# A change to a kernel

A Trainium2 kernel in raw Bass. Each change is traced through the code before it is run; then its result is given, and at the end why.

## The inputs

From the reference program:

~~~python
D_MODEL = 1024
BATCH = 1
SEQ = 256
DEPTH = 2
N_META = 16
EXPAND = 2
D_INNER = EXPAND * D_MODEL
BLOCK = 128
ROPE_THETA = 10000.0
EPS = 1e-6
NEG_INF = -1e30
MLA_HEADS = 8
MLA_Q_RANK = 384
MLA_KV_RANK = 256
MLA_NOPE = 128
MLA_ROPE = 64
MLA_QK = MLA_NOPE + MLA_ROPE
MLA_V = 128
MLA_WIDTH = MLA_HEADS * MLA_V
SWA_HEADS = 8
SWA_KV_HEADS = 2
SWA_REP = SWA_HEADS // SWA_KV_HEADS
SWA_HEAD_DIM = 128
SWA_WINDOW = 128
SWA_WIDTH = SWA_HEADS * SWA_HEAD_DIM
SWA_KV_WIDTH = SWA_KV_HEADS * SWA_HEAD_DIM
LRU_WIDTH = D_INNER
LRU_BLOCKS = 16
LRU_BLOCK_DIM = LRU_WIDTH // LRU_BLOCKS
LRU_C = 8.0
CONV_WIDTH = 4
CONV_PAD_LEFT = 2
CONV_PAD_RIGHT = 1
EVEN_SPLITS = (MLA_Q_RANK, MLA_KV_RANK, MLA_ROPE, SWA_WIDTH, SWA_KV_WIDTH, SWA_KV_WIDTH, D_INNER)
EVEN_IN = MLA_Q_RANK + MLA_KV_RANK + MLA_ROPE + SWA_WIDTH + 2 * SWA_KV_WIDTH + D_INNER
ODD_SPLITS = (LRU_WIDTH, D_INNER)
ODD_IN = LRU_WIDTH + D_INNER
N_EVEN = (DEPTH + 1) // 2
N_ODD = DEPTH // 2
CHUNK = 64
def setup_inputs(seed=0):
    out = dict(first_inputs(seed))
    for name, value in second_inputs(seed + 1).items():
        if name != "x":
            out[name + "_2"] = value
    return out
def setup_inputs(seed=0):
    import zlib
    import numpy as np
    out = dict(_drawn_inputs(seed))
    spreads = {}
    factors = {'norm_g': 7.154,
     'mla_g_q_lat': 8.0,
     'mla_g_kv_lat': 8.0,
     'mla_g_qn': 8.0,
     'mla_g_kn': 8.0,
     'swa_g_qn': 8.0,
     'swa_g_kn': 8.0,
     'swa_sink': 8.0,
     'lru_b_a': 64.0,
     'lru_b_x': 62.419,
     'lb_logits_2': 200.0,
     'hgrn_norm_2': 200.0,
     'lru_conv_b': 8.0,
     'ffn1_norm_2': 8.0,
     'ffn1_w_gate_2': 7.73,
     'ffn1_w_up_2': 7.203,
     'ffn1_w_down_2': 7.214,
     'mix_norm_2': 36.601,
     'pool_w_2': 5.001,
     'pool_scale_2': 51.553,
     'w_pool_proj_2': 4.983,
     'ffn2_norm_2': 8.0,
     'ffn2_w_gate_2': 7.696,
     'ffn2_w_up_2': 7.245,
     'ffn2_w_down_2': 7.247,
     'w_hgrn_proj_2': 3.05}
    for name, (base, spread) in spreads.items():
        noise = np.random.default_rng([zlib.crc32(name.encode()), seed]).standard_normal(out[name].shape)
        drawn = base * np.exp(spread * noise) if base else spread * noise
        out[name] = jnp.asarray(drawn.astype(out[name].dtype))
    for name, factor in factors.items():
        out[name] = (out[name] * factor).astype(out[name].dtype)
    return out
~~~

## The kernel

This version passes the check below. Parts that the changes do not touch are left out, as marked.

~~~python
from contextlib import ExitStack, contextmanager
import numpy as np
import concourse.bass as bass
from concourse import mybir
F32 = mybir.dt.float32
F32R = mybir.dt.float32r
U32 = mybir.dt.uint32
ALU = mybir.AluOpType
ACT = mybir.ActivationFunctionType
AX_X = mybir.AxisListType.X
P = 128
D = 1024
# ... lines 13 to 15 left out
T1 = N_META + SEQ
T2 = SEQ
EPS = 1e-6
LAYERS = 2
NEVER = -1e30
RING = 6
RAW = 3
LEAD = 4
FIRST = 2
SLAB = 8 * P
FF = 2816 // P
FFN_SLABS = 3 * FF
HEADS = 4
HD = HEADS * T2
LEVELS = (1, 2, 4, 8, 16, 32, 64, 128)
M_F, M_I, M_Q, M_U, M_OG, M_G, M_PW, M_MIX = 0, 4, 8, 12, 16, 20, 32, 37
MIX_SLABS = M_MIX + 2 * DC
LAYER_SLABS = 2 * FFN_SLABS + MIX_SLABS + 1
# ... lines 34 to 44 stand in the diff
    return (0, 8, 20, 32)[g]
def o_gate(g):
    return (4, 12, 24, 36)[g]
def o_out(g):
    return (16, 28)[g]
O_SLABS = 56
LRU_SLABS = 8
WHOLE_SLABS = LRU_SLABS + 8
WHOLE = 4
O_RING = O_SLABS - WHOLE_SLABS
def odd_source():
    ring, lru, out = [0] * O_RING, [], []
    for g in range(GROUPS):
        for r in range(4):
            ring[o_u(g) + r] = (0, 10, 20, 34)[g] + r
# ... lines 60 to 71 left out
def odd_place(kind, n, q=0):
# ... lines 73 to 77 left out
NH = 8
# ... lines 79 to 93 left out
class Count:
    def __init__(self, eng, sem):
        self.eng, self.sem, self.base, self.k = eng, sem, 0, 0
# ... lines 97 to 99 left out
    def wait(self):
        self.eng.wait_ge(self.sem, self.base + self.k)
    def step(self, ins):
        self.up(ins)
        self.wait()
# ... lines 105 to 113 left out
def program(nc, stream, x0, cols, rope, mats, band, levels, inv_count, out):
    slabs = stream.shape[0]
    ncols = cols.shape[1]
    with ExitStack() as ctx:
        def sb(name, shape, dt=F32):
            return ctx.enter_context(nc.sbuf_tensor(name, shape, dt))
        def sem(name):
            return ctx.enter_context(nc.semaphore(name))
        PS = ctx.enter_context(nc.psum_tensor("PS", [P, 8, 512], F32))
# ... lines 123 to 127 left out
        YH = sb("YH", [P, 16, T1], F32R)
        YL = sb("YL", [P, 16, T1], F32R)
        zH, zL = YH[:, 0:DC, :], YL[:, 0:DC, :]
        cH, cL = YH[:, DC:DC + 5, :], YL[:, DC:DC + 5, :]
# ... lines 132 to 136 left out
        C = sb("C", [P, ncols])
# ... lines 138 to 142 left out
        qscale = sb("qscale", [P, 2 * NH, 3])
        gain = sb("gain", [P, 1])
        fixed = sb("fixed", [P, 1])
        eps_col = fixed[:, 0:1]
# ... lines 147 to 149 left out
        work = sb("work", [P, 22464])
# ... lines 151 to 163 left out
        QS, KS, G = part(NH, T1), part(2, T1), part(16, T1)
# ... lines 165 to 167 left out
        XG, RT = part(2, 2, T1), part(2, T1)
        TAB = part(4, T1)
        swap64, swap128 = part(P), part(P)
        cf = G[:, 0:5, :]
        csq = zf
        usq = [zf[:, 3 * b:3 * b + 3, :] for b in range(2)]
        UR = zf[:, 6:8, :]
# ... lines 175 to 197 left out
        nH, nL = YH[:, DC:2 * DC, :], YL[:, DC:2 * DC, :]
        dH, dL = YH[:, 0:4, 0:T2], YL[:, 0:4, 0:T2]
        pH, pL = YH[:, 4:8, 0:T2], YL[:, 4:8, 0:T2]
        M = fz
        landed = [sem(f"landed{i}") for i in range(RAW)]
        hi_ready, lo_ready, w_used = sem("hi_ready"), sem("lo_ready"), sem("w_used")
        x_loaded, p_loaded, c_loaded, x_ready = sem("x_loaded"), sem("p_loaded"), sem("c_loaded"), sem("x_ready")
        consts, warm_ready, zeroed = sem("consts"), sem("warm_ready"), sem("zeroed")
        diag_ready, spread_done = sem("diag_ready"), sem("spread_done")
        sq_ready, ssq_ready, ms_ready, root_ready = sem("sq_ready"), sem("ssq_ready"), sem("ms_ready"), sem("root_ready")
        zf_ready, zhi_ready, zlo_ready = sem("zf_ready"), sem("zhi_ready"), sem("zlo_ready")
        sg_ready = sem("sg_ready")
        hf_ready, hhi_ready, hlo_ready = sem("hf_ready"), sem("hhi_ready"), sem("hlo_ready")
        dve_step, act_step, pool_step = sem("dve_step"), sem("act_step"), sem("pool_step")
        lb_d, lb_a = sem("lb_d"), sem("lb_a")
# ... lines 213 to 219 stand in the diff
        ga_tanh, gate_ready, mr_ready, sink_done, s_done, nb_ready, e_done, p_ready = sem("ga_tanh"), sem("gate_ready"), sem("mr_ready"), sem("sink_done"), sem("s_done"), sem("nb_ready"), sem("e_done"), sem("p_ready")
        t_done, pt_ready, pv_done = sem("t_done"), sem("pt_ready"), sem("pv_done")
        y_ready, yhi_ready, ylo_ready = sem("y_ready"), sem("yhi_ready"), sem("ylo_ready")
        sp_d, sp_a = sem("sp_d"), sem("sp_a")
        whole_landed, whole_used = [sem(f"whole_landed{i}") for i in range(WHOLE)], sem("whole_used")
        tap_done, xc_ready, lru_done, lru_out = sem("tap_done"), sem("xc_ready"), sem("lru_done"), sem("lru_out")
        gs_ready, gp_ready, li_ready, la_ready, tau_ready, sw_ready = sem("gs_ready"), sem("gp_ready"), sem("li_ready"), sem("la_ready"), sem("tau_ready"), sem("sw_ready")
        oy_ready, oyhi_ready, oylo_ready = sem("oy_ready"), sem("oyhi_ready"), sem("oylo_ready")
        fsig_ready, logsig_ready, mixf_ready = sem("fsig_ready"), sem("logsig_ready"), sem("mixf_ready")
        ksig_ready, ps_ready, ex_ready = sem("ksig_ready"), sem("ps_ready"), sem("ex_ready")
        m_ready, lv_done, a_ready = sem("m_ready"), sem("lv_done"), sem("a_ready")
        d_ready, dhi_ready, dlo_ready = sem("d_ready"), sem("dhi_ready"), sem("dlo_ready")
        phi_ready, plo_ready = sem("phi_ready"), sem("plo_ready")
        o_done, osq_ready, oss_done, odiag_ready, ospread_done, oms_ready, oroot_ready = sem("o_done"), sem("osq_ready"), sem("oss_done"), sem("odiag_ready"), sem("ospread_done"), sem("oms_ready"), sem("oroot_ready")
        hg_ready, ghi_ready, glo_ready = sem("hg_ready"), sem("ghi_ready"), sem("glo_ready")
# ... lines 235 to 240 left out
        START2 = Slab(0, 0).at(E_SLABS + O_RING)
# ... lines 242 to 248 left out
        K_MIX = FFN_SLABS
        def ffn_g(f):
            return 2 * f if f < 2 else 5 + 3 * (f - 2)
        def ffn_d(f):
            return 7 + 3 * (f - 1) if f else 4
        def mix_p(m):
            return M_MIX + (2 * m - 1 if m else 0)
        def mix_o(m):
            return M_MIX + min(2 * m + 2, 2 * DC - 1)
        def even(k):
            return Slab(0, 0).at(k)
        def odd(k):
            return Slab(0, 0).at(E_SLABS + k)
        def highs(s):
            return s.n + 1
# ... lines 264 to 273 stand in the diff
        def roots_before(i):
            return sum(kind in KEYS for kind, _ in UNITS[:i])
        def turns_before(i):
            return sum(kind != "mk" for kind, _ in UNITS[:i])
        block = ctx.enter_context(nc.Block())
        @block.sync
        def _(sp):
            sp.dma_start(X[:], x0).then_inc(x_loaded, 16)
            sp.dma_start(ident[:], mats[:, 2, :]).then_inc(p_loaded, 16)
            sp.dma_start(C[:], cols).then_inc(p_loaded, 16)
            for s in range(RAW):
                sp.dma_start(raw[:, s, :], stream[s]).then_inc(landed[s], 16)
            sp.dma_start(TAB[:], rope).then_inc(c_loaded, 16)
            for i, m in enumerate((swap64, swap128)):
                sp.dma_start(m, mats[:, i, :]).then_inc(c_loaded, 16)
            first = -(-(E_SLABS + O_RING) // RAW)
            for n in range(RAW, first * RAW):
                sp.wait_ge(lo_ready, n - RAW + 1)
                source = EVEN_SOURCE[n] if n < E_SLABS else E_SLABS + RING_SOURCE[n - E_SLABS] if n < E_SLABS + O_RING else n + WHOLE_SLABS
# ... lines 293 to 305 left out
        def _(pool):
# ... lines 307 to 310 left out
            pool.memset(qscale[:], 1.0).then_inc(consts, 1)
# ... lines 312 to 318 left out
            pool.memset(fixed[:, 0:1], EPS).then_inc(consts, 1)
            pool.wait_ge(uout_ready, len(UNITS))
            pool.dma_start(MASK, band).then_inc(m_loaded, 16)
            pool.wait_ge(x_ready, 4)
            for i in range(WHOLE_SLABS):
# ... lines 324 to 327 left out
                pool.dma_start(WL[:, i % WHOLE, :], stream[E_SLABS + WHOLE_SOURCE[i]]).then_inc(whole_landed[i % WHOLE], 16)
# ... lines 329 to 337 left out
            for lay in range(LAYERS):
# ... lines 339 to 346 left out
                step.wait()
# ... lines 348 to 361 left out
        def _(act):
            step = Count(act, act_step)
            def split(s):
# ... lines 365 to 367 left out
                act.activation(w_hi[:, s.slot, :], raw[:, s.slot % RAW, :], ACT.Copy).then_inc(hi_ready, 1)
            def norm(v, xr, T, xo):
# ... lines 370 to 376 left out
                act.activation(warm[:, 1:2], warm[:, 0:1], ACT.Sqrt)
                act.wait_ge(ms_ready, v + 1)
                w, n = tiles(T)
                act.activation(rs[0:w, 0:n], rs[0:w, 0:n], ACT.Sqrt).then_inc(root_ready, 1)
            def norm_hi(v, T):
                for c in range(DC):
                    act.wait_ge(zf_ready, v * DC + c + 1)
                    act.activation(zH[:, c, 0:T], zf[:, c, 0:T], ACT.Copy).then_inc(zhi_ready, 1)
            def enter(xr, col, last=False):
# ... lines 386 to 388 left out
                def high(c):
                    act.wait_ge(x_ready, xr + c // 2 + 1)
                    act.activation(zH[:, c, 0:T2], X[:, c, XO:], ACT.Copy, scale=C[:, bass.ds(col + c, 1)]).then_inc(xhi_done, 1)
# ... lines 392 to 399 left out
            def root(e, columns=False):
                act.activation(warm[:, 1:2], warm[:, 0:1], ACT.Sqrt)
                act.wait_ge(xss_done, e + 1)
                last = act.activation(rsb, PS[:, 0, 0:T2], ACT.Sqrt, bias=eps_col, scale=1.0 / D)
                if columns:
                    last = act.activation(rsc, PS[:, 1, 0:2], ACT.Sqrt, bias=eps_col, scale=1.0 / D)
                last.then_inc(xroot_ready, 1)
            def ffn(base, f0, e):
                def turn(g, f, b, d):
# ... lines 409 to 417 left out
                    act.activation(hH[:, b, 0:T2], hf[:, b, :], ACT.Copy).then_inc(hhi_ready, 1)
# ... lines 419 to 425 left out
            def mixer(lay, e):
                base = layer_slab(lay, K_MIX)
                def normed(c):
                    act.wait_ge(zf_ready, (lay + 2) * DC + c + 1)
                    act.activation(nH[:, c, 0:T2], zf[:, c, 0:T2], ACT.Copy).then_inc(zhi_ready, 1)
# ... lines 431 to 434 left out
                def later(k):
# ... lines 436 to 440 left out
                    elif k < M_OG:
                        last = act.activation(u[:, k - M_U, POOL_PAD:], at, ACT.Copy)
                    elif k < M_G:
                        h = k - M_OG
                        hn = lay * C_LAYER + C2 + C_HN + h
                        act.activation(heads(og, h), at, ACT.Copy, scale=C[:, hn:hn + 1])
                        last = act.activation(heads(Ee, h), at, ACT.Tanh, scale=0.5)
                    else:
                        last = act.activation(gt[:, k - M_G, :], at, ACT.Tanh, scale=0.5)
# ... lines 450 to 452 left out
                act.preload_act_table_set("natural_log_exp_and_others")
# ... lines 454 to 458 left out
                step.step(act.activation(Ee[:], Ee[:], ACT.Exp, scale=-1.0))
                act.activation(Lg[:], Ee[:], ACT.Ln, bias=1.0).then_inc(fsig_ready, 1)
# ... lines 461 to 467 left out
                for h in range(4):
                    step.up(act.activation(heads(Pf, h), heads(Lg, h), ACT.Abs, bias=lb[:, 10, lay, h:h + 1]))
                step.wait()
                step.step(act.activation(Pf[:], Pf[:], ACT.Exp, scale=-1.0))
                split(base.at(M_I + 3 + LEAD))
                act.activation(Pf[:], Pf[:], ACT.Ln, bias=1.0).then_inc(mixf_ready, 1)
                for k in range(M_Q, M_U):
                    later(k)
                def exps(j, m):
                    act.wait_ge(ps_ready, lay * 8 + j + 1)
                    ml, mr = tree(M, m)
                    if j:
                        act.wait_ge(lv_done, lay * 9 + j + 1)
                        act.activation(ml, tree(Sf, m)[0], ACT.Exp).then_inc(ex_ready, 1)
                    act.activation(mr, tree(Pf, m)[1], ACT.Exp).then_inc(ex_ready, 1)
# ... lines 483 to 485 left out
                act.activation(Kt[:], Sf[:], ACT.Exp).then_inc(ksig_ready, 1)
# ... lines 487 to 490 left out
                for t in range(2):
                    last = act.activation(V[:, t, :], PS[:, 2 + t, :], ACT.Copy, scale=rsc[:, t:t + 1])
                last.then_inc(v_out, 1)
                for j, m in enumerate(LEVELS):
# ... lines 495 to 498 left out
                    if j == 5:
                        act.wait_ge(d_ready, lay + 1)
                        act.activation(dH[:], wa[:, :, POOL_PAD:], ACT.Copy).then_inc(dhi_ready, 1)
                split(base.at(M_PW + LEAD))
                act.wait_ge(w_used, base.at(M_PW).n + 1)
                for g in range(4):
                    ps = lay * C_LAYER + C2 + C_PS + g
                    last = act.activation(pH[:, g, :], PS[:, 6 + g // 2, (g % 2) * T2:(g % 2 + 1) * T2], ACT.Copy,
                                          scale=C[:, ps:ps + 1])
# ... lines 508 to 512 left out
                act.activation(warm[:, 1:2], warm[:, 0:1], ACT.Sqrt)
                act.wait_ge(oms_ready, lay + 1)
                act.activation(rms[:], rms[:], ACT.Sqrt).then_inc(oroot_ready, 1)
                later(M_G + 14)
                later(M_G + 15)
                act.wait_ge(hg_ready, lay + 1)
                act.activation(dH, zf[:, 4:8, 0:T2], ACT.Copy).then_inc(ghi_ready, 1)
                for m in range(DC):
                    split(base.at(mix_p(m) + LEAD))
                    if m:
                        split(base.at(mix_o(m - 1) + LEAD))
                    act.wait_ge(mf_ready, lay * DC + m + 1)
                    act.activation(hH[:, m % 2, 0:T2], hf[:, m % 2, :], ACT.Copy).then_inc(mhi_ready, 1)
                split(base.at(mix_o(DC - 1) + LEAD))
            def job(s, jobs):
                split(s.at(LEAD))
                act.wait_ge(w_used, s.n + 1)
                for j, dst, rows, width in jobs:
                    act.activation(dst, PS[0:rows, 4 + j % 4, 0:width], ACT.Copy).then_inc(job_out, 1)
# ... lines 532 to 538 stand in the diff
                        act.wait_ge(uout_ready, i - 1)
                if kind == "pe":
                    act.activation(SQPE[0:64], PE_[0:64], ACT.Square)
                    last = act.activation(XG[:, b, 0, :], PE_[:], ACT.Copy, scale=C[:, C_KR:C_KR + 1])
                elif kind == "mk":
                    last = act.activation(usq[b][:, 0:2, :], KN[:, pair, :], ACT.Square)
                elif kind == "mq":
                    act.activation(usq[b][:, 0:2, :], QN[:, pair, :], ACT.Square)
                    act.activation(usq[b][:, 2, :], QR[:, j, :], ACT.Square)
                    last = act.activation(XG[:, b, 0, :], QR[:, j, :], ACT.Copy, scale=C[:, C_QR:C_QR + 1])
                else:
                    src, g = (KS[:, 0:2, :], C_SK) if kind == "sk" else (QS[:, pair, :], C_SQ)
                    act.activation(usq[b][:, 0:2, :], src, ACT.Square)
                    last = act.activation(XG[:, b, :, :], src, ACT.Copy, scale=C[:, g:g + 1])
                last.then_inc(usq_ready, 1)
            def unit_root(i):
# ... lines 555 to 561 stand in the diff
                act.wait_ge(job_out, 5)
# ... lines 563 to 589 stand in the diff
                for i in range(2):
                    job(even(E_V + i), [(J_V + 3 * i + t, VM[0:m, t, 512 * i:512 * i + 512], m, 512) for t, (_, m) in enumerate(ROWS)])
# ... lines 592 to 599 stand in the diff
                        act.wait_ge(t_done, n - 1)
                    for t, (_, m) in enumerate(ROWS):
                        act.wait_ge(nb_ready, 3 * n + t + 1)
                        act.activation(SB[b][0:m, t, 0:T1], PS[0:m, t, 0:T1], ACT.Exp, bias=stat[0:m, b, 1, t:t + 1],
                                       scale=qscale[0:m, n, t:t + 1], accum_out=stat[0:m, b, 2, t:t + 1]).then_inc(e_done, 1)
                    if kind:
                        act.activation(stat[0:96, b, 3, :], stat[0:96, b, 1, :], ACT.Exp,
                                       bias=C[0:96, C_SINK + n - NH:C_SINK + n - NH + 1]).then_inc(sink_done, 1)
                def gate(n):
                    act.wait_ge(w_used, even(E_G + n).n + 1)
                    act.activation(G[:, n, :], PS[:, 7, 0:T1], ACT.Tanh, scale=0.5).then_inc(ga_tanh, 1)
                def take_pt(n):
                    b = n % 2
                    act.wait_ge(t_done, n + 1)
                    if n >= 2:
                        act.wait_ge(pv_done, n - 1)
                    act.activation(PT[b][0:96, 0:2, :], PS[0:96, 3:5, 0:T1], ACT.Copy)
                    act.activation(PT[b][0:80, 2, :], PS[0:80, 5, 0:T1], ACT.Copy).then_inc(pt_ready, 1)
                def high(n):
                    act.wait_ge(y_ready, n + 1)
                    if n == NH:
                        act.wait_ge(w_used, even(E_G + 15).n + 1)
                    act.activation(YH[:, y_slot(n), :], G[:, n, :], ACT.Copy).then_inc(yhi_ready, 1)
                for n in range(2 * NH):
                    split(even(E_G + n + LEAD))
                    exps(n)
                    if n == 3:
                        act.wait_ge(m_loaded, 16)
                        for t in range(3):
                            act.activation(maskR[t], MASK[:, t, :], ACT.Copy)
                        act.activation(identR, ident[:], ACT.Copy).then_inc(mr_ready, 1)
# ... lines 631 to 634 left out
                for k in range(16):
                    split(even(E_O + k + LEAD))
                    if k < NH:
                        high(NH + k)
                    if k == 1:
                        act.wait_ge(sp_d, 1)
                        act.activation(sp[:, 1], sp[:, 0], ACT.Exp, scale=-1.0).then_inc(sp_a, 1)
                        act.wait_ge(lb_d, 1)
                        act.activation(lb[:, 1], lb[:, 0], ACT.Exp).then_inc(lb_a, 1)
                    if k == 3:
                        act.wait_ge(lb_d, 2)
                        act.activation(lb[:, 7], lb[:, 5], ACT.Ln).then_inc(lb_a, 1)
                        act.activation(lb[:, 8], lb[:, 6], ACT.Ln).then_inc(lb_a, 1)
            def odd_layer():
                def tap(g, r):
# ... lines 650 to 656 left out
                    act.activation(XC[:, g % 2, r, :], PS[:, odd_bank("u", n), 0:T1], ACT.Identity, scale=C[:, w:w + 1],
                                   bias=C[:, C_CB + n:C_CB + n + 1]).then_inc(tap_done, 1)
                def gates(g, r):
# ... lines 660 to 662 left out
                    for q in range(4):
                        act.wait_ge(lru_done, 4 * n + q + 1)
                        d = q // 2
                        bias = (C_BX if q % 2 else C_BA) + 16 * d + n
                        dst = (LI if q % 2 else LW)[:, g % 2, 2 * r + d, :]
                        act.activation(dst, PS[:, odd_bank("lru", n, q), 0:T1], ACT.Tanh, scale=0.5,
                                       bias=C[:, bias:bias + 1]).then_inc(lru_out, 1)
                def output_gate(g, r):
# ... lines 671 to 676 left out
                    act.activation(GS[:, r, :], PS[:, odd_bank("gate", n), 0:T2], ACT.Tanh, scale=0.5).then_inc(gs_ready, 1)
                def decay(g, r):
                    k = 4 * g + r
                    act.wait_ge(lru_out, 4 * k + 4)
                    for d in range(2):
                        n = 16 * d + k
                        last = act.activation(LA[:, g % 2, 2 * r + d, :], LW[:, g % 2, 2 * r + d, :], ACT.Exp, scale=sp[:, 1, n:n + 1],
                                              bias=sp[:, 1, n:n + 1])
                    last.then_inc(la_ready, 1)
                def tau(g, r):
                    k = 4 * g + r
                    act.wait_ge(la_ready, k + 1)
                    for d in range(2):
                        n = 16 * d + k
                        lw = LW[:, g % 2, 2 * r + d, :]
                        last = act.activation(lw, lw, ACT.Tanh, scale=sp[:, 3, n:n + 1], bias=sp[:, 3, n:n + 1])
                    last.then_inc(tau_ready, 1)
                def roots(g):
                    act.wait_ge(tau_ready, 4 * g + 4)
                    if g < LAST:
                        act.activation(LW[:, g % 2], LW[:, g % 2], ACT.Sqrt, scale=0.25).then_inc(sw_ready, 1)
                    else:
                        for r in range(4):
                            lw = LW[:, g % 2, 2 * r:2 * r + 2, :]
                            act.activation(lw, lw, ACT.Sqrt, scale=0.25).then_inc(sw_ready, 1)
                def high(g, r):
                    n = 4 * g + r
                    act.wait_ge(oy_ready, n + 1)
                    act.activation(YH[:, 8 + n, 0:T2], GR[:, g % 2, r, :], ACT.Copy).then_inc(oyhi_ready, 1)
# ... lines 706 to 759 left out
        def _(dve):
# ... lines 761 to 765 left out
            def norm(v, xr, T, xo, col):
                dve.wait_ge(ssq_ready, v + 1)
                w, n = tiles(T)
                dve.tensor_scalar(rs[0:w, 0:n], PS[0:w, 6, 0:n], 1.0 / D, EPS, ALU.mult, ALU.add).then_inc(ms_ready, 1)
                dve.wait_ge(root_ready, v + 1)
                step.step(dve.reciprocal(rs[0:w, 0:n], rs[0:w, 0:n]))
# ... lines 772 to 786 left out
            def residual(n, s, scale, j):
# ... lines 788 to 794 left out
                dve.scalar_tensor_tensor(xs, PS[:, j, :].rearrange("p (c t) -> p c t", c=2), scale, xs,
# ... lines 796 to 804 left out
            def enter(e, n, s, scale, col):
# ... lines 806 to 809 left out
                residual(n, s, scale, 0)
                residual(n, s, scale, 1)
                low(0)
                low(1)
                residual(n, s, scale, 2)
                low(2)
                low(3)
                residual(n, s, scale, 3)
# ... lines 818 to 822 left out
            def root(e, columns=False):
                dve.wait_ge(xroot_ready, e + 1)
                if columns:
                    dve.reciprocal(rsc, rsc)
                dve.reciprocal(rsb, rsb).then_inc(rsb_ready, 1)
# ... lines 828 to 852 left out
            def mixer(lay, e, col):
# ... lines 854 to 890 left out
                step.wait()
# ... lines 892 to 940 left out
                step.wait()
# ... lines 942 to 944 left out
                dve.tensor_scalar(rms[:], PS[:, 0, 0:8], 4.0 / P, 4.0 * EPS, ALU.mult, ALU.add).then_inc(oms_ready, 1)
                split(base.at(M_PW + 2 + LEAD))
                dve.wait_ge(oroot_ready, lay + 1)
                step.step(dve.reciprocal(rms[:], rms[:]))
# ... lines 949 to 979 left out
            def middle_parts():
                dve.wait_ge(sp_a, 1)
                step.step(dve.tensor_scalar(sp[:, 2], sp[:, 1], 2.0, None, ALU.add))
                step.step(dve.reciprocal(sp[:, 2], sp[:, 2]))
# ... lines 984 to 994 left out
                step.step(dve.tensor_tensor(lb[:, 2, 0], lb[:, 1, 0], lb[:, 1, 1], ALU.add))
                step.step(dve.reciprocal(lb[:, 2, 1], lb[:, 2, 0]))
                step.up(dve.tensor_tensor(lb[:, 3, 0], lb[:, 1, 0], lb[:, 2, 1], ALU.mult))
                step.step(dve.tensor_tensor(lb[:, 3, 1], lb[:, 1, 1], lb[:, 2, 1], ALU.mult))
                step.step(dve.tensor_tensor(lb[:, 2, 0], lb[:, 3, 0], lb[:, 3, 1], ALU.add))
                step.up(dve.tensor_tensor(lb[:, 4, 0], lb[:, 3, 0], lb[:, 3, 0], ALU.subtract))
                step.step(dve.tensor_tensor(lb[:, 4, 1], lb[:, 2, 0], lb[:, 3, 0], ALU.subtract))
                step.step(dve.tensor_scalar(lb[:, 9], lb[:, 4], -1.0, 1.0, ALU.mult, ALU.add))
                step.up(dve.tensor_scalar(lb[:, 5], lb[:, 4], 1e-18, None, ALU.max))
                dve.tensor_scalar(lb[:, 6], lb[:, 9], 1e-18, None, ALU.max).then_inc(lb_d, 1)
                step.up(dve.tensor_scalar(lb[:, 2], lb[:, 4], 0.0, NEVER, ALU.is_le, ALU.mult))
                step.step(dve.tensor_scalar(lb[:, 3], lb[:, 9], 0.0, NEVER, ALU.is_le, ALU.mult))
            def last_parts():
                dve.wait_ge(lb_a, 3)
                step.up(dve.tensor_tensor(lb[:, 7], lb[:, 7], lb[:, 2], ALU.add))
# ... lines 1010 to 1022 stand in the diff
                def unit(i):
                    kind, j = UNITS[i]
                    b = i % 2
                    dve.wait_ge(uss_done, i + 1)
                    if kind in KEYS:
                        if kind == "mk":
                            dve.scalar_tensor_tensor(RT[:], PS[:, 0:2, 0:T1], 1.0 / 192, SQPE[:, None, :].to_broadcast([P, 2, T1]),
                                                     ALU.mult, ALU.add).then_inc(ums_ready, 1)
                        else:
                            dve.wait_ge(cf_ready, 5)
                            dve.tensor_scalar(RT[:], PS[:, 0:2, 0:T1], 1.0 / 128, EPS, ALU.mult, ALU.add).then_inc(ums_ready, 1)
                    elif kind == "pe":
                        step.step(dve.tensor_scalar(SQPE[:], PS[:, 0, 0:T1], 1.0 / 192, EPS, ALU.mult, ALU.add))
                    else:
                        n = 2 * j if kind == "mq" else NH + 2 * j
                        dve.tensor_copy(qscale[0:96, n:n + 2, 0:2], PS[0:96, 0:2, 0:2])
                        dve.tensor_copy(qscale[0:80, n:n + 2, 2:3], PS[0:80, 0:2, 2:3])
                    if kind in ("pe", "mq"):
                        dve.tensor_tensor(ROT[b][:, 0, :], PS[:, 2, 0:T1], TAB[:, 1, :], ALU.mult).then_inc(us_read, 1)
                        step.up(dve.tensor_tensor(XG[:, b, 0, :], XG[:, b, 0, :], TAB[:, 0, :], ALU.mult))
                    elif kind != "mk":
                        dve.tensor_tensor(ROT[b], PS[:, 2:4, 0:T1], TAB[:, 3:4, :].to_broadcast([P, 2, T1]), ALU.mult).then_inc(us_read, 1)
                        step.up(dve.tensor_tensor(XG[:, b], XG[:, b], TAB[:, 2:3, :].to_broadcast([P, 2, T1]), ALU.mult))
                def finish(i):
                    kind, j = UNITS[i]
# ... lines 1048 to 1054 stand in the diff
                        last = dve.tensor_tensor(KR[64:128, 2 * j + 1, :], PER[64:128, :], UR[64:128, 1, :], ALU.mult)
                    else:
                        if kind not in KEYS:
                            step.wait()
                        dve.wait_ge(us_read, turns_before(i) + 1)
                        if kind in ("pe", "mq"):
                            last = dve.tensor_tensor(PER[:] if kind == "pe" else QR[:, j, :], ROT[b][:, 0, :], XG[:, b, 0, :], ALU.add)
                        elif kind == "sq":
                            last = dve.tensor_tensor(QS[:, pair, :], ROT[b], XG[:, b], ALU.add)
                        else:
                            step.step(dve.tensor_tensor(ROT[b], ROT[b], XG[:, b], ALU.add))
                            last = dve.tensor_tensor(KS[:], ROT[b], UR, ALU.mult)
                    last.then_inc(uout_ready, 1)
                def units_at(p):
                    if p - 1 in UNIT_AT:
                        finish(UNIT_AT.index(p - 1))
                    if p in UNIT_AT:
                        unit(UNIT_AT.index(p))
                for i in range(E_KS):
# ... lines 1074 to 1088 stand in the diff
                split(even(E_VS + LEAD))
                dve.wait_ge(uout_ready, len(UNITS))
                step.up(dve.tensor_scalar(qscale[:, 0:NH], qscale[:, 0:NH], 1.0 / 192, EPS, ALU.mult, ALU.add))
# ... lines 1092 to 1098 stand in the diff
                step.step(dve.tensor_scalar(nq[:], qscale[:, NH:], -1.0, None, ALU.mult))
                def shift(n):
                    b, kind, h = n % 2, n // NH, n % NH
                    for t, (_, m) in enumerate(ROWS):
                        dve.wait_ge(s_done, 3 * n + t + 1)
                        top = stat[0:m, b, 0, t:t + 1]
                        step.step(dve.tensor_reduce(top, PS[0:m, t, 0:T1], AX_X, ALU.max))
                        if kind:
                            last = dve.scalar_tensor_tensor(stat[0:m, b, 1, t:t + 1], top, nq[0:m, h, t:t + 1], nsink[0:m, h:h + 1],
                                                            ALU.mult, ALU.min)
                        else:
                            last = dve.scalar_tensor_tensor(stat[0:m, b, 1, t:t + 1], top, -1.0, qscale[0:m, n, t:t + 1], ALU.mult, ALU.mult)
                        last.then_inc(nb_ready, 1)
                def normalize(n):
                    b, kind, h = n % 2, n // NH, n % NH
# ... lines 1114 to 1117 left out
                    step.up(dve.reciprocal(stat[0:96, b, 0, 0:2], stat[0:96, b, 2, 0:2]))
                    step.step(dve.reciprocal(stat[0:80, b, 0, 2:3], stat[0:80, b, 2, 2:3]))
# ... lines 1120 to 1132 left out
                for n in range(2 * NH):
                    shift(n)
                    split(even(E_G + n + LEAD))
# ... lines 1136 to 1142 left out
                for k in range(16):
                    split(even(E_O + k + LEAD))
# ... lines 1145 to 1152 left out
                for c in range(0, DC, 2):
                    if c < DC - 2:
                        dve.wait_ge(sums_ready, c // 2 + 1)
                    else:
                        dve.wait_ge(w_used, even(E_SLABS - 1).n + 1)
# ... lines 1158 to 1249 left out
        def _(pe):
# ... lines 1251 to 1270 left out
            def from_z(s, to, v=None, T=T2, xo=0):
                pe.wait_ge(lo_ready, s.n + 1)
                for k in range(DC):
                    if v is not None:
                        pe.wait_ge(zlo_ready, v * DC + k + 1)
                    last = mm3(to, s, k, zH[:, k, xo:xo + T], zL[:, k, xo:xo + T], k == 0, k == DC - 1)
                last.then_inc(w_used, 1)
                return last
# ... lines 1279 to 1289 left out
            def job(j, rows=P, width=T1):
                if j >= 4:
                    pe.wait_ge(job_out, j - 3)
                return PS[0:rows, 4 + j % 4, 0:width]
# ... lines 1294 to 1299 left out
            def even_layer():
                for i in range(6):
                    from_z(even(i), job(i), 0 if i == 0 else None, T1)
                for c in range(5):
                    pe.wait_ge(csq_ready, c + 1)
                    last = pe.matmul(PS[:, c // 3, 0:T1], ones[:], csq[:, c, :], start=(c in (0, 3)), stop=(c in (2, 4)))
                    if c in (2, 4):
                        last.then_inc(css_done, 1)
                def unit(i):
                    kind, j = UNITS[i]
                    b = i % 2
                    if i and UNITS[i - 1][0] == "mk":
# ... lines 1312 to 1315 left out
                    if kind in ("mq", "sq"):
                        for a in range(2):
                            for t, (m0, m) in enumerate(ROWS):
                                to = PS[0:m, a, t:t + 1]
                                pe.matmul(to, usq[b][:, a, m0:m0 + m], ones[:, 0:1], start=True, stop=(kind == "sq"))
                                if kind == "mq":
                                    pe.matmul(to, usq[b][:, 2, m0:m0 + m], halves[:, a:a + 1], start=False, stop=True)
                    elif kind in KEYS:
                        for a in range(2):
                            last = pe.matmul(PS[:, a, 0:T1], ones[:], usq[b][:, a, :], start=True, stop=True)
                    else:
                        pe.matmul(PS[:, 0, 0:T1], ones[:], SQPE[:], start=True, stop=True)
                    if kind in ("pe", "mq"):
                        last = pe.matmul(PS[:, 2, 0:T1], swap64, XG[:, b, 0, :], start=True, stop=True)
                    elif kind != "mk":
                        for a in range(2):
                            last = pe.matmul(PS[:, 2 + a, 0:T1], swap128, XG[:, b, a, :], start=True, stop=True)
                    last.then_inc(uss_done, 1)
                def units_at(p):
                    if p in UNIT_AT:
                        unit(UNIT_AT.index(p))
                for i in range(2):
# ... lines 1338 to 1348 stand in the diff
                    pe.wait_ge(lo_ready, s.n + 1)
                    for a in range(4):
                        to = job(J_K + 4 * i + a)
                        for k in range(2):
# ... lines 1353 to 1358 stand in the diff
                    for a in range(2):
                        to = job(J_Q + 2 * i + a)
                        for k in range(3):
                            last = mm3(to, s, 3 * a + k, cH[:, k, :], cL[:, k, :], k == 0, k == 2)
                    last.then_inc(w_used, 1)
                    units_at(E_Q + i)
                for i in range(2):
                    s = even(E_V + i)
                    pe.wait_ge(lo_ready, s.n + 1)
                    for t, (m0, m) in enumerate(ROWS):
                        to = job(J_V + 3 * i + t, m, 512)
                        for k in range(2):
                            last = rows3(to, (cH, cL), 3 + k, m0, m, s, k * 512, 512, k == 0, k == 1)
                    last.then_inc(w_used, 1)
                    units_at(E_V + i)
                for i in range(2):
                    s = even(E_VS + i)
                    pe.wait_ge(lo_ready, s.n + 1)
                    for t, (m0, m) in enumerate(ROWS):
                        to = job(J_VS + t, m, 256)
# ... lines 1379 to 1381 left out
                pe.wait_ge(uout_ready, len(UNITS))
                pe.wait_ge(job_out, J_END)
                def scores(n):
# ... lines 1385 to 1387 left out
                    for t, (m0, m) in enumerate(ROWS):
# ... lines 1389 to 1394 left out
                        else:
                            pe.matmul(to, QS[:, h, m0:m0 + m], KS[:, h // 4, :], start=True, stop=False)
# ... lines 1397 to 1416 left out
                for n in range(2 * NH):
# ... lines 1418 to 1421 left out
                    from_z(even(E_G + n), PS[:, 7, 0:T1], None, T1)
                    turned(n)
                for k in range(16):
                    s = even(E_O + k)
# ... lines 1426 to 1441 left out
            def odd_layer():
# ... lines 1443 to 1470 left out
                for g in range(GROUPS):
                    for r in range(4):
                        from_z(odd(o_u(g) + r), tile("u", 4 * g + r), 1 if g == r == 0 else None, T1)
                    for r in range(4):
# ... lines 1475 to 1482 left out
                        from_z(odd(o_gate(g) + r), tile("gate", n, 0, T2), None, T2, XO)
# ... lines 1484 to 1507 left out
            def ffn(base, f0, e):
                def gate_up(g, f, b):
                    pe.wait_ge(hf_ready, f - 1)
                    from_z(g, PS[:, 4 + b, 0:T2])
                    from_z(g.at(1), PS[:, 6 + b, 0:T2])
# ... lines 1513 to 1658 left out
def _first_slabs(a):
    w = a["even_w_in"][0]
    kpe = w[:, 640:704]
    out = list(_tiles(w[:, 0:640])) + list(_tiles(np.concatenate([kpe, kpe], 1)))
    out += list(_tiles(w[:, 1728:1984])) + list(_tiles(w[:, 704:1728])) + list(_side_by_side(w[:, 1984:2240], 4))
# ... lines 1664 to 1671 left out
    out += list(_tiles(w[:, 2240:4288])) + list(_rows(a["even_w_out"][0]))
    assert len(out) == E_SLABS
# ... lines 1674 to 1676 left out
    out += list(w[0:4])
    for g in range(GROUPS):
# ... lines 1679 to 1681 left out
        if g < LAST:
            out += list(w[4 * g + 4:4 * g + 8])
        if g in OUT_AFTER:
            out += list(wo[4 * OUT_AFTER[g]:4 * OUT_AFTER[g] + 4])
    return out + list(wo[8:16])
# ... lines 1687 to 1692 left out
def _layer_slabs(a, l):
# ... lines 1694 to 1696 left out
    out += list(t[8:12]) + list(_side_by_side(w[:, 1536:2048], 2)) + list(t[4:8]) + list(t[0:4]) + list(t[16:32])
    out.append(_filled(list(a["pool_w_2"][l])))
    out += list(t[32:36])
    pp, hp = a["w_pool_proj_2"][l].reshape(4, P, DC, P), a["w_hgrn_proj_2"][l].reshape(4, P, DC, P)
    mix = [_filled(list(pp[:, :, m]) + list(hp[:, :, m])) for m in range(DC)]
# ... lines 1702 to 1723 left out
def _constants():
# ... lines 1725 to 1739 left out
    bias = np.where(seen, 0.0, NEVER).astype(np.float32)
    band = np.zeros((P, 3, T1), np.float32)
    for t, (m0, m) in enumerate(ROWS):
        band[0:m, t] = bias[m0:m0 + m]
# ... lines 1744 to 1751 left out
def kernel(**inputs):
# ... lines 1753 to 1756 left out
    assert len(slabs) == E_SLABS + O_SLABS
    for l in range(LAYERS):
        slabs += _layer_slabs(a, l)
    while len(slabs) % RAW or len(slabs) < E_SLABS + O_SLABS + LAYERS * LAYER_SLABS + LEAD:
# ... lines 1761 to 1772 left out
~~~

## The check

Each version is built for the chip and then run in the instruction-level simulator with its race detector on. The run must end, and the outputs must be finite and agree with the reference within bounds. A version can fail by a data race, a semaphore race, a deadlock, NaN or inf, wrong values, a read of memory that it has not written, or a refusal by the build. The simulator fills memory that was never written with NaN and refuses most reads of bytes that still belong to an earlier tile.

## Change 1, to the kernel above

~~~diff
--- before.py
+++ after.py
@@ -34,11 +34,13 @@
 POOL_PAD = 16
 MIX_TILES = 28
 EARLY = 5
-E_C, E_PE, E_KS, E_QS, E_K, E_Q, E_V, E_VS, E_G, E_O = 0, 5, 6, 8, 16, 18, 24, 26, 28, 44
+E_C, E_PE, E_KS, E_K, E_Q, E_V, E_VS, E_G, E_O = 0, 5, 6, 10, 18, 24, 26, 28, 44
 E_SLABS = E_O + 16
+def e_qs(i):
+    return 8 + i if i < 2 else 10 + i
 Q_ORDER = (4, 5, 0, 1, 2, 3)
 def even_source():
-    return list(range(E_K)) + [24, 25] + [18 + i for i in Q_ORDER] + [26, 27, 16, 17] + list(range(E_G, E_SLABS))
+    return list(range(10)) + [24, 25] + list(range(10, 16)) + [18 + i for i in Q_ORDER] + [26, 27, 16, 17] + list(range(E_G, E_SLABS))
 GROUPS = 4
 LAST = GROUPS - 1
 def o_u(g):
@@ -213,7 +215,7 @@
         tile_out, v_out = sem("tile_out"), sem("v_out")
         c2_loaded, u2_clear = sem("c2_loaded"), sem("u2_clear")
         job_out, m_loaded = sem("job_out"), sem("m_loaded")
-        csq_ready, css_done, cms_ready, croot_ready = sem("csq_ready"), sem("css_done"), sem("cms_ready"), sem("croot_ready")
+        csq_ready, css_done, croot_ready = sem("csq_ready"), sem("css_done"), sem("croot_ready")
         cf_ready, chi_ready, clo_ready = sem("cf_ready"), sem("chi_ready"), sem("clo_ready")
         usq_ready, uss_done, ums_ready, uroot_ready, uout_ready = sem("usq_ready"), sem("uss_done"), sem("ums_ready"), sem("uroot_ready"), sem("uout_ready")
         us_read, qms_ready, qroot_ready = sem("us_read"), sem("qms_ready"), sem("qroot_ready")
@@ -264,10 +266,12 @@
         RING_SOURCE, WHOLE_SOURCE = odd_source()
         def odd_bank(kind, n, q=0):
             return odd_place(kind, n, q)[0]
-        J_KS, J_QS, J_K, J_Q, J_V, J_VS, J_END = 6, 8, 16, 24, 36, 42, 45
+        J_KS, J_K, J_Q, J_V, J_VS, J_END = 6, 10, 24, 36, 42, 45
+        J_QS = (8, 9) + tuple(range(18, 24))
         EVEN_SOURCE = even_source()
-        UNITS = [("pe", 0), ("sk", 0)] + [(kind, j) for kind in ("sq", "mk", "mq") for j in range(4)]
-        UNIT_AT = (7, 9, 11, 12, 14, 16, 17, 18, 19, 20, 21, 22, 23, 24)
+        UNITS = [("pe", 0), ("sk", 0), ("sq", 0), ("mk", 0), ("mk", 1), ("mk", 2), ("sq", 1), ("mk", 3), ("sq", 2), ("sq", 3)]
+        UNITS += [("mq", j) for j in range(4)]
+        UNIT_AT = (7, 9, 11, 12, 13, 14, 15, 16, 17, 19, 21, 22, 23, 24)
         KEYS = ("sk", "mk")
         def y_slot(n):
             return (n + NH) % (2 * NH)
@@ -532,7 +536,7 @@
             def unit_squares(i):
                 kind, j = UNITS[i]
                 b, pair = i % 2, slice(2 * j, 2 * j + 2)
-                act.wait_ge(job_out, {"pe": 6, "sk": J_QS, "sq": J_QS + 2 * j + 2, "mk": J_K + 2 * j + 2, "mq": J_Q + 2 * j + 6}[kind])
+                act.wait_ge(job_out, {"pe": 6, "sk": J_KS + 2, "sq": J_QS[2 * j + 1] + 1, "mk": J_K + 2 * j + 2, "mq": J_Q + 2 * j + 6}[kind])
                 if i >= 2:
                     act.wait_ge(uss_done, i - 1)
                     if kind != "mk":
@@ -555,7 +559,8 @@
                 if UNITS[i][0] in KEYS:
                     k = roots_before(i)
                     act.wait_ge(ums_ready, k + 1)
-                    act.activation(UR, RT[:], ACT.Sqrt).then_inc(uroot_ready, 1)
+                    step.step(act.activation(UR, RT[:], ACT.Ln))
+                    act.activation(UR, UR, ACT.Exp, scale=-0.5).then_inc(uroot_ready, 1)
             def even_layer():
                 for i in range(5):
                     job(even(i), [(i, cf[:, i, :], P, T1)])
@@ -563,27 +568,32 @@
                 for c in range(5):
                     act.activation(csq[:, c, :], cf[:, c, :], ACT.Square).then_inc(csq_ready, 1)
                 job(even(E_PE), [(5, PE_[:], P, T1)])
-                for i in range(2):
-                    job(even(E_KS + i), [(J_KS + i, KS[:, i, :], P, T1)])
-                act.wait_ge(cms_ready, 2)
-                act.activation(RT[:], RT[:], ACT.Sqrt).then_inc(croot_ready, 1)
+                act.preload_act_table_set("natural_log_exp_and_others")
+                act.wait_ge(css_done, 2)
+                act.activation(RT[:, 0, :], PS[:, 0, 0:T1], ACT.Ln, bias=eps_col, scale=1.0 / 384)
+                step.step(act.activation(RT[:, 1, :], PS[:, 1, 0:T1], ACT.Ln, bias=eps_col, scale=1.0 / 256))
+                act.activation(RT[:], RT[:], ACT.Exp, scale=-0.5).then_inc(croot_ready, 1)
                 def units_at(p):
                     if p + 1 in UNIT_AT:
                         unit_squares(UNIT_AT.index(p + 1))
                     if p in UNIT_AT:
                         unit_root(UNIT_AT.index(p))
-                units_at(E_KS)
-                units_at(E_KS + 1)
-                for i in range(8):
-                    job(even(E_QS + i), [(J_QS + i, QS[:, i, :], P, T1)])
-                    units_at(E_QS + i)
-                    if i == 2:
-                        for c in range(5):
-                            act.wait_ge(cf_ready, c + 1)
-                            act.activation(cH[:, c, :], cf[:, c, :], ACT.Copy).then_inc(chi_ready, 1)
+                def swa_query(i):
+                    job(even(e_qs(i)), [(J_QS[i], QS[:, i, :], P, T1)])
+                    units_at(e_qs(i))
+                for i in range(2):
+                    job(even(E_KS + i), [(J_KS + i, KS[:, i, :], P, T1)])
+                    units_at(E_KS + i)
+                for c in range(5):
+                    act.wait_ge(cf_ready, c + 1)
+                    act.activation(cH[:, c, :], cf[:, c, :], ACT.Copy).then_inc(chi_ready, 1)
+                for i in range(2):
+                    swa_query(i)
                 for i in range(2):
                     job(even(E_K + i), [(J_K + a, KN[:, a, :], P, T1) for a in range(4 * i, 4 * i + 4)])
                     units_at(E_K + i)
+                for i in range(2, 8):
+                    swa_query(i)
                 for i, q in enumerate(Q_ORDER):
                     job(even(E_Q + i), [(J_Q + 2 * i + a, QN[:, 2 * q + a, :] if q < 4 else QR[:, 2 * q + a - 8, :], P, T1) for a in range(2)])
                     units_at(E_Q + i)
@@ -592,8 +602,10 @@
                     units_at(E_V + i)
                 split(even(E_VS + LEAD))
                 act.wait_ge(qms_ready, 1)
-                act.activation(qscale[:], qscale[:], ACT.Sqrt).then_inc(qroot_ready, 1)
+                step.step(act.activation(qscale[:], qscale[:], ACT.Ln))
+                act.activation(qscale[:], qscale[:], ACT.Exp, scale=-0.5).then_inc(qroot_ready, 1)
                 job(even(E_VS + 1), [(J_VS + t, VS[0:m, t, :], m, 256) for t, (_, m) in enumerate(ROWS)])
+                act.preload_act_table_set("exp_and_others")
                 def exps(n):
                     b, kind = n % 2, n // NH
                     if n >= 2:
@@ -1010,13 +1022,8 @@
                 step.step(dve.tensor_tensor(lb[:, 8], lb[:, 8], lb[:, 3], ALU.add))
                 step.step(dve.tensor_tensor(lb[:, 10], lb[:, 8], lb[:, 7], ALU.subtract))
             def even_layer():
-                def c_norm():
-                    dve.wait_ge(css_done, 2)
-                    dve.tensor_scalar(RT[:, 0, :], PS[:, 0, 0:T1], 1.0 / 384, EPS, ALU.mult, ALU.add).then_inc(cms_ready, 1)
-                    dve.tensor_scalar(RT[:, 1, :], PS[:, 1, 0:T1], 1.0 / 256, EPS, ALU.mult, ALU.add).then_inc(cms_ready, 1)
                 def c_scale():
                     dve.wait_ge(croot_ready, 1)
-                    step.step(dve.reciprocal(RT[:], RT[:]))
                     for c in range(5):
                         dve.scalar_tensor_tensor(cf[:, c, :], cf[:, c, :], C[:, C_CN + c:C_CN + c + 1], RT[:, c // 3, :],
                                                  ALU.mult, ALU.mult).then_inc(cf_ready, 1)
@@ -1048,7 +1055,6 @@
                     b, pair = i % 2, slice(2 * j, 2 * j + 2)
                     if kind in KEYS:
                         dve.wait_ge(uroot_ready, roots_before(i) + 1)
-                        step.step(dve.reciprocal(UR, UR))
                     if kind == "mk":
                         dve.scalar_tensor_tensor(KN[:, pair, :], KN[:, pair, :], gain[:], UR, ALU.mult, ALU.mult)
                         dve.tensor_tensor(KR[0:64, 2 * j, :], PER[0:64, :], UR[0:64, 0, :], ALU.mult)
@@ -1074,15 +1080,13 @@
                     split(even(i + LEAD))
                 step.up(dve.tensor_tensor(gain[:], C[:, C_QN:C_QN + 1], C[:, C_KN:C_KN + 1], ALU.mult))
                 split(even(E_KS + LEAD))
-                c_norm()
+                c_scale()
                 dve.wait_ge(c_loaded, 16 * 3)
                 dve.wait_ge(consts, 4)
                 for p in range(E_KS + 1, E_VS):
                     split(even(p + LEAD))
-                    if p == E_QS:
-                        c_scale()
                     units_at(p)
-                    if p == E_QS + 3:
+                    if p == E_KS + 2:
                         for c in range(5):
                             dve.wait_ge(chi_ready, c + 1)
                             dve.tensor_tensor(cL[:, c, :], cf[:, c, :], f32(cH[:, c, :]), ALU.subtract).then_inc(clo_ready, 1)
@@ -1092,7 +1096,6 @@
                 dve.tensor_scalar(qscale[:, NH:], qscale[:, NH:], 1.0 / 128, EPS, ALU.mult, ALU.add).then_inc(qms_ready, 1)
                 split(even(E_VS + 1 + LEAD))
                 dve.wait_ge(qroot_ready, 1)
-                step.step(dve.reciprocal(qscale[:], qscale[:]))
                 step.up(dve.tensor_scalar(nsink[:], C[:, C_SINK:C_SINK + NH], -1.0, None, ALU.mult))
                 step.up(dve.tensor_scalar(qscale[:, 0:NH], qscale[:, 0:NH], QK_SCALE[0], None, ALU.mult))
                 step.step(dve.tensor_scalar(qscale[:, NH:], qscale[:, NH:], QK_SCALE[1], None, ALU.mult))
@@ -1338,11 +1341,13 @@
                     from_z(even(E_KS + i), job(J_KS + i), None, T1)
                     if i == 0:
                         pe.wait_ge(c_loaded, 16 * 3)
-                        pe.wait_ge(cms_ready, 2)
+                        pe.wait_ge(croot_ready, 1)
                     units_at(E_KS + i)
-                for i in range(8):
-                    from_z(even(E_QS + i), job(J_QS + i), None, T1)
-                    units_at(E_QS + i)
+                def swa_query(i):
+                    from_z(even(e_qs(i)), job(J_QS[i]), None, T1)
+                    units_at(e_qs(i))
+                for i in range(2):
+                    swa_query(i)
                 pe.wait_ge(clo_ready, 5)
                 for i in range(2):
                     s = even(E_K + i)
@@ -1353,6 +1358,8 @@
                             last = mm3(to, s, 2 * a + k, cH[:, 3 + k, :], cL[:, 3 + k, :], k == 0, k == 1)
                     last.then_inc(w_used, 1)
                     units_at(E_K + i)
+                for i in range(2, 8):
+                    swa_query(i)
                 for i in range(6):
                     s = even(E_Q + i)
                     pe.wait_ge(lo_ready, s.n + 1)
~~~

### Trace

1. Hunks in order.
   - Slab table: E_K 16→10, `e_qs`, `even_source`.
   - Semaphores: `cms_ready` dropped.
   - Job and unit tables: J_K=10, J_QS=(8,9,18..23), UNITS, UNIT_AT.
   - ACT `unit_squares`: job_out thresholds.
   - ACT `unit_root`: Sqrt becomes Ln then Exp into UR (zf 6:8).
   - ACT `even_layer`: RT from PS banks 0 and 1 by Ln/Exp with `eps_col`, chi moved earlier, loops reordered.
   - ACT qscale: Ln/Exp, plus a table preload.
   - DVE: `c_norm` and the RT reciprocal removed.
   - DVE `finish`: the UR reciprocal and its step wait removed.
   - DVE loop: `c_scale` and cL moved earlier.
   - DVE: the qscale reciprocal removed.
   - PE: waits `croot_ready`, loops reordered.

2. Do the slab tables still agree? `e_qs` gives 8,9,12..17, and E_K gives 10,11. `even_source` has 10+2+6+6+4 = 28 entries before E_G; positions 10,11 take sources 24,25 and positions 12..17 take 10..15. In the old list, positions 16,17 held 24,25 and 8..15 held the queries. Jobs: 8,9, then 10..17 on slabs 10,11, then 18..23, then 24. PE and ACT both walk them in that order, so banks `4 + j % 4` rotate consistently. Closed.

3. Do ACT's squares read what has been evacuated? Squares run at p = UNIT_AT−1.
   - sk at 8 needs job_out 8, and has 9.
   - sq0 at 10 needs 10, and has 14.
   - mk0 at 11 needs 12, mk1 at 12 needs 14, mk2 at 13 needs 16; all eight K jobs are out at p=11.
   - sq1 at 14 needs J_QS[3]+1 = 20, and has 21.
   - mk3 at 15 needs 18.
   - sq2 at 16 needs 22, and has 23.
   - sq3 at 18 needs 24.
   - mq0 at 20 needs 30, and has exactly 30. mq3 at 23 needs 36, and has 36.

   All of these hold.

4. Can the earlier normalisation deadlock? ACT computes croot after job 5, needing only css_done. PE passes `croot_ready` at slab 6. DVE's split of slab 10 needs ACT's high half, issued inside ACT's job of slab 6, after croot. `c_scale` then feeds chi, which ACT waits for after slab 7. ACT's job(8) issues split 12, letting DVE reach p = E_KS+2 = 8 and write cL. PE runs slabs 8 and 9 without cL and only then waits for clo_ready 5. At p=9 PE raises uss_done 2, DVE raises ums_ready 1, and ACT's root passes. In the middle, sq1 (i=6) squares at p=14 wait for uout_ready 5. DVE's finish(4) is at p=14 after split 18, which ACT issued in the same slab's job before the wait. mq3 at 24 is finished at 25, before E_VS. No cycle appears.

5. Is RT ordered on ACT? Two Lns write RT[:,0] and RT[:,1], and `step.step` waits on the second. The Trainium skill gives ScalarE's queue as strict FIFO, and the kernel signals groups by the last member throughout. The Exp is then released to DVE through croot_ready. PS banks 0 and 1 are next written by PE in unit pe at p=7, after `pe.wait_ge(croot_ready, 1)`. This closes on that wait.

6. Who writes `eps_col` before the new Ln? `pool.memset(fixed[:, 0:1], EPS).then_inc(consts, 1)`. DVE's printed `dve.wait_ge(consts, 4)` comes after `c_scale`, too late to help. Any ACT or PE wait on consts lies in left-out lines, so this remains an open doubt, not a finding.

7. What did the removed `step.step(dve.reciprocal(UR, UR))` guard besides UR? `step.step` waits on the whole step count, including earlier `step.up` calls. Take sk, i=1, b=1.
   - At p=9, `unit` issues RT with ums_ready, then `ROT[b]` with us_read, then `step.up(dve.tensor_tensor(XG[:, b], XG[:, b], TAB..., ALU.mult))`. That `step.up` only increments.
   - At p=10, `finish(1)` waits `uroot_ready` ≥ 1.
   - sk is in KEYS and not mk, so it enters the else branch. `if kind not in KEYS: step.wait()` is skipped.
   - It waits `us_read` ≥ turns_before(1)+1 = 2, then issues `step.step(dve.tensor_tensor(ROT[b], ROT[b], XG[:, b], ALU.add))`.

   This add reads XG[:,1], just written by the multiply. The step wait now comes after the add.

8. Does another wait cover that multiply? `uroot_ready` comes from ACT after `ums_ready`, raised by the RT op that precedes the multiply. `us_read` 2 is raised by the ROT op, also before it. Between p=9 and p=10 DVE issues split(14). It consumes the high half that ACT makes in job(10), after slab 9's job and the sk root. Those depend on w_used, ums_ready 1 and stream landings whose lo_ready counts (12 for raw slot 14%3) precede the multiply. No printed wait is raised by the multiply or by a later DVE instruction. The split's body is left out, but no such dependence shows in what is printed.

9. Does DVE queue order suffice? The Trainium skill says that the DRAIN does not make a same-engine read-after-write safe, and that a semaphore is the ordering. It also reports that one intervening DVE op hid the stale read in measurement, and the split is such an op. That is an observation about timing, not an ordering edge. The code's own `step.wait()` for non-KEYS kinds guards exactly this XG read; for sk the reciprocal's step did the job. The pair is therefore unordered for a detector that goes by semaphores.

10. Does mk suffer too? It reads KN, PER, SQPE-derived UR and `gain`. `gain` is covered by the pe unit's `step.step`. UR comes by uroot_ready. PER (uout_ready 1) reaches DVE through ACT's uout wait in later unit squares, then usq/uss. KN comes through job and squares. mk issues no XG multiply. Only sk is exposed.

11. Remaining places. RT for sk waits cf_ready 5, protecting `c_scale`'s reads. UR's Ln then Exp is stepped and gives the inverse root of a positive value with EPS inside. qscale comes by qroot_ready; its two scalings end in a `step.step` before nq. Unwritten qscale rows hold 1.0, so Ln is finite. usq (zf 0:6) and UR (zf 6:8) stay disjoint, and csq is consumed before croot.

12. Weighing: stream order, thresholds, arithmetic and liveness hold. The sk rotation's XG multiply and the following add lost their only wait, on every schedule. The `eps_col` doubt is of the same class and only possible. The forecast is that the race detector reports the XG read-after-write on the Vector engine.

Verdict before the run: it fails with a data race (chance of passing: 8 in 100).

### Result

The version failed with a data race.

~~~text
RaceCondition: Single-core race (core 0)
READ(work) without proper synchronization with prior op WRITE(work) which is DVE instruction #51, but this READ is only synchronized with DVE instructions through #50.
Prior Instruction I-2845 : DVE TensorTensor out=[dt.float32@work_set+19890:[[22464, 128], [1, 544]]] in=[dt.float32@work_set+19890:[[22464, 128], [1, 544]], dt.float32@work_set+21522:[[22464, 128], [0, 2], [1, 272]]] op=AluOpType.mult  update:S[dve_step]++1
Current Instruction I-2850 : DVE TensorTensor wait:S[us_read]>=2 out=[dt.float32@work_set+14146:[[22464, 128], [1, 544]]] in=[dt.float32@work_set+14146:[[22464, 128], [1, 544]], dt.float32@work_set+19890:[[22464, 128], [1, 544]]] op=AluOpType.add  update:S[dve_step]++1
~~~

## Trying a fix

Steps 7 to 9 of the trace found this fault. Write I-2845 (DVE #51) is the sk multiply into XG[:, 1]; read I-2850 is `finish(1)`'s add, which waits only for `us_read` 2 and is ordered through #50. Waiting on the step count before that add supplies the missing edge.

~~~diff
--- before.py
+++ after.py
@@ -1061,6 +1061,5 @@
                         last = dve.tensor_tensor(KR[64:128, 2 * j + 1, :], PER[64:128, :], UR[64:128, 1, :], ALU.mult)
                     else:
-                        if kind not in KEYS:
-                            step.wait()
+                        step.wait()
                         dve.wait_ge(us_read, turns_before(i) + 1)
                         if kind in ("pe", "mq"):
~~~

The `else` branch now waits for every counted DVE step, including the XG multiply, before `pe`, `sk`, `sq` or `mq` adds. For `sk` that multiply is already issued and needs nothing later, so no cycle arises and no count changes. The `mk` branch reads no XG. A fault hidden by the first remains possible, such as the left-out ordering of `eps_col` or of PE's bank reuse between reordered units; the printed waits make this less likely than a pass. Chance of passing: 87 in 100.

The patched version passed the check.

The run confirms that the wait removes the reported race and that no second fault shows in the simulator; the patched version was not run on a chip. The patch cures the fault. In the printed lines, the last step counted before `finish(1)` is the XG multiply itself, so the wait adds no order beyond the one needed, and the other kinds in that branch already waited. No part of the change is given up, and the printed code shows no other place to mend.

## Why change 1 failed

The deciding rule is that `step.up` only increments `dve_step`, and `step.step` waits only after its own instruction. A later Vector instruction that reads the result needs in front of it a wait on the step count, another wait that can pass only after that result is complete, or an explicit drain. The message applies this rule within one engine. Before the change, `step.step(dve.reciprocal(UR, UR))` gave "sk" that wait.

The Trainium skill's VectorE page agrees that the DRAIN does not make a same-engine read-after-write safe. That page also measured one intervening DVE op removing the stale read. `split(even(p + LEAD))` stands between the two, and its body is left out. Whether a chip would read stale data here is therefore unclear, and it was not tested.

The trace in hindsight. The forecast before the first run was right. Step 7 decided it, and what it says of the XG multiply, the later add and the skipped `step.wait()` holds.

Step 5 is false in part: "PS banks 0 and 1 are next written by PE in unit pe at p=7". Unit "pe" writes banks 0 and 2; bank 1 is next written by "sk" at p = 9. Both follow the `croot_ready` wait, so the closure stands. Step 11 says that unwritten `qscale` rows hold 1.0 at the Ln. The memset gives them 1.0, but the two `tensor_scalar` operations before the Ln turn it into 1/192 + EPS or 1/128 + EPS. These are positive, so the Ln is still finite.

Step 8 rested in part on the left-out body of `split`, and step 10 on left-out PE waits. Step 6 left the `eps_col` doubt open. The patched version keeps those lines and passed, which settles it for the simulator only.

To carry over. When a change removes an instruction wrapped in `step.step`, list every earlier instruction on that engine, with `step.up` or without, whose result a later instruction reads or overwrites, or whose input a later one overwrites. Check that before that access each one still meets a wait, on the step count or another semaphore, that can pass only after it completes, or an explicit drain, for every branch, including one that skips `step.wait()`.
